# Deeper weight staging in the shared weight pool, with the SBUF budget rebalanced by a smaller dynamic-DMA scratch

A Trainium2 kernel in Tile, reviewed for correctness before it was run.

## The reference

~~~python
import math
import jax, jax.numpy as jnp
from jax import lax
import numpy as np
D_MODEL = 2048
BATCH = 1
SEQ = 512
DEPTH = 1
GRID_W = 64
PLE_DIM = 256
MIX_W = D_MODEL
RWKV_W = MIX_W // 2
NAT_W = MIX_W - RWKV_W
HEAD_SIZE = 64
RWKV_HEADS = RWKV_W // HEAD_SIZE
NAT_HEADS = NAT_W // HEAD_SIZE
DECAY_LORA = 64
ICLR_LORA = 64
N_DIR = 2
NAT_KH = 8
NAT_KW = 16
NORM_EPS = 1e-6
LNX_EPS = 64e-5
DECAY_SCALE = math.exp(-0.5)
O_R = 0
O_K = RWKV_W
O_V = 2 * RWKV_W
O_WD = 3 * RWKV_W
O_AD = O_WD + N_DIR * DECAY_LORA
SHIFT_W = O_AD + N_DIR * ICLR_LORA
O_G_RWKV = SHIFT_W
O_NAT = SHIFT_W + RWKV_W
IN_W = O_NAT + 4 * NAT_W
kernel_name = "hybrid_rwkv7_natten2d_bidir_block"
def rms_norm(x, g):
    xf = x.astype(jnp.float32)
    y = xf * lax.rsqrt(jnp.mean(xf * xf, axis=-1, keepdims=True) + NORM_EPS)
    return (y * g.astype(jnp.float32)).astype(x.dtype)
def centred_shift_mix(z, mu_prev, mu_next):
    prev = jnp.pad(z[:, :-1], ((0, 0), (1, 0), (0, 0)))
    nxt = jnp.pad(z[:, 1:], ((0, 0), (0, 1), (0, 0)))
    return z + mu_prev * (prev - z) + mu_next * (nxt - z)
def wkv7_scan(r, w, k, v, a_vec, b_vec, reverse):
    bsz, _, nh, n = r.shape
    xs = tuple(jnp.moveaxis(t, 1, 0) for t in (r, w, k, v, a_vec, b_vec))
    def step(state, inp):
        r_t, w_t, k_t, v_t, a_t, b_t = inp
        sa = jnp.einsum('bhvk,bhk->bhv', state, a_t)
        state = (state * w_t[:, :, None, :]
                 + sa[..., None] * b_t[:, :, None, :]
                 + v_t[..., None] * k_t[:, :, None, :])
        y = jnp.einsum('bhvk,bhk->bhv', state, r_t)
        return state, y
    s0 = jnp.zeros((bsz, nh, n, n), jnp.float32)
    _, ys = lax.scan(step, s0, xs, reverse=reverse)
    return jnp.moveaxis(ys, 0, 1)
def rwkv7_branch(zs, gate, w0, w2, a0, a2, k_k, k_a, r_k, lnx_w, lnx_b):
    bsz, t_len, _ = zs.shape
    zf = zs.astype(jnp.float32)
    hd = (bsz, t_len, RWKV_HEADS, HEAD_SIZE)
    r = zf[..., O_R:O_K]
    k = zf[..., O_K:O_V]
    v = zf[..., O_V:O_WD]
    wd = zf[..., O_WD:O_AD].reshape(bsz, t_len, N_DIR, DECAY_LORA)
    ad = zf[..., O_AD:SHIFT_W].reshape(bsz, t_len, N_DIR, ICLR_LORA)
    f32 = lambda a: a.astype(jnp.float32)
    decay = jnp.exp(-DECAY_SCALE * jax.nn.sigmoid(
        f32(w0) + jnp.einsum('btdr,drc->btdc', jnp.tanh(wd), f32(w2))))
    iclr = jax.nn.sigmoid(f32(a0) + jnp.einsum('btdr,drc->btdc', ad, f32(a2)))
    kk = (k * f32(k_k)).reshape(hd)
    kk = kk / jnp.maximum(jnp.sqrt(jnp.sum(kk * kk, axis=-1, keepdims=True)), 1e-12)
    k_dir = k[:, :, None, :] * (1.0 + (iclr - 1.0) * f32(k_a))
    rh, vh = r.reshape(hd), v.reshape(hd)
    ys = []
    for d in range(N_DIR):
        ys.append(wkv7_scan(rh, decay[:, :, d].reshape(hd), k_dir[:, :, d].reshape(hd), vh,
                            -kk, kk * iclr[:, :, d].reshape(hd), reverse=(d == 1)))
    y = ys[0] + ys[1]
    mu = jnp.mean(y, axis=-1, keepdims=True)
    var = jnp.mean(jnp.square(y - mu), axis=-1, keepdims=True)
    y = (y - mu) * lax.rsqrt(var + LNX_EPS)
    y = y * f32(lnx_w).reshape(RWKV_HEADS, HEAD_SIZE) + f32(lnx_b).reshape(RWKV_HEADS, HEAD_SIZE)
    bonus = jnp.sum(rh * k.reshape(hd) * f32(r_k), axis=-1, keepdims=True) * vh
    out = (y + bonus).reshape(bsz, t_len, RWKV_W) * jax.nn.silu(gate.astype(jnp.float32))
    return out.astype(zs.dtype)
def nat2d_branch(q, k, v, rpb):
    bsz, t_len, _ = q.shape
    rows = t_len // GRID_W
    kh = min(NAT_KH, rows)
    scale = HEAD_SIZE ** -0.5
    def to_grid(a):
        return a.reshape(bsz, rows, GRID_W, NAT_HEADS, HEAD_SIZE).transpose(0, 3, 1, 2, 4)
    qg, kg, vg = to_grid(q), to_grid(k), to_grid(v)
    row_start = jnp.clip(jnp.arange(rows) - kh // 2, 0, rows - kh)
    cols = jnp.arange(GRID_W)
    col_idx = jnp.clip(cols - NAT_KW // 2, 0, GRID_W - NAT_KW)[:, None] + jnp.arange(NAT_KW)[None, :]
    bias_c = col_idx - cols[:, None] + (NAT_KW - 1)
    def one_row(args):
        r, q_row = args
        rs = row_start[r]
        k_rows = lax.dynamic_slice_in_dim(kg, rs, kh, axis=2)
        v_rows = lax.dynamic_slice_in_dim(vg, rs, kh, axis=2)
        k_nb = k_rows[:, :, :, col_idx]
        v_nb = v_rows[:, :, :, col_idx]
        s = jnp.einsum('bhcd,bhicjd->bhcij', q_row, k_nb).astype(jnp.float32) * scale
        bias_r = rs + jnp.arange(kh) - r + (NAT_KH - 1)
        bias = rpb[:, bias_r[None, :, None], bias_c[:, None, :]]
        s = s + bias.astype(jnp.float32)[None]
        prob = jax.nn.softmax(s.reshape(bsz, NAT_HEADS, GRID_W, kh * NAT_KW), axis=-1)
        prob = prob.reshape(bsz, NAT_HEADS, GRID_W, kh, NAT_KW).astype(q.dtype)
        return jnp.einsum('bhcij,bhicjd->bhcd', prob, v_nb)
    out = lax.map(one_row, (jnp.arange(rows), jnp.moveaxis(qg, 2, 0)))
    return out.transpose(1, 0, 3, 2, 4).reshape(bsz, t_len, NAT_W)
def setup_inputs(seed: int = 0) -> dict:
    key = jax.random.key(seed)
    ks = jax.random.split(key, 24)
    nrm = lambda k, s: jax.random.normal(k, s, jnp.float32)
    return {
        "x": nrm(ks[0], (BATCH, SEQ, D_MODEL)),
        "p": nrm(ks[1], (DEPTH, BATCH, SEQ, PLE_DIM)),
        "norm_mix_g": 1.0 + 0.02 * nrm(ks[2], (DEPTH, D_MODEL)),
        "w_in": nrm(ks[3], (DEPTH, D_MODEL, IN_W)) * D_MODEL ** -0.5,
        "shift_mu_prev": jax.random.uniform(ks[4], (DEPTH, SHIFT_W), jnp.float32, 0.0, 0.5),
        "shift_mu_next": jax.random.uniform(ks[5], (DEPTH, SHIFT_W), jnp.float32, 0.0, 0.5),
        "decay_w0": jax.random.uniform(ks[6], (DEPTH, N_DIR, RWKV_W), jnp.float32, -6.0, 1.0),
        "decay_w2": nrm(ks[7], (DEPTH, N_DIR, DECAY_LORA, RWKV_W)) * 0.5 * DECAY_LORA ** -0.5,
        "iclr_a0": 0.5 * nrm(ks[8], (DEPTH, N_DIR, RWKV_W)),
        "iclr_a2": nrm(ks[9], (DEPTH, N_DIR, ICLR_LORA, RWKV_W)) * 0.5 * ICLR_LORA ** -0.5,
        "k_k": 0.85 + 0.05 * nrm(ks[10], (DEPTH, RWKV_W)),
        "k_a": 1.0 + 0.05 * nrm(ks[11], (DEPTH, RWKV_W)),
        "r_k": 0.1 * nrm(ks[12], (DEPTH, RWKV_HEADS, HEAD_SIZE)),
        "lnx_w": 1.0 + 0.02 * nrm(ks[13], (DEPTH, RWKV_W)),
        "lnx_b": 0.02 * nrm(ks[14], (DEPTH, RWKV_W)),
        "nat_rpb": 0.1 * nrm(ks[15], (DEPTH, NAT_HEADS, 2 * NAT_KH - 1, 2 * NAT_KW - 1)),
        "w_out": nrm(ks[16], (DEPTH, MIX_W, D_MODEL)) * MIX_W ** -0.5,
        "ple_norm_g": 1.0 + 0.02 * nrm(ks[17], (DEPTH, D_MODEL)),
        "w_ple_gate": nrm(ks[18], (DEPTH, D_MODEL, D_MODEL)) * D_MODEL ** -0.5,
        "w_ple_proj": nrm(ks[19], (DEPTH, PLE_DIM, D_MODEL)) * PLE_DIM ** -0.5,
        "final_norm_g": 1.0 + 0.02 * nrm(ks[20], (D_MODEL,)),
    }
def reference(x, p, norm_mix_g, w_in, shift_mu_prev, shift_mu_next, decay_w0, decay_w2,
              iclr_a0, iclr_a2, k_k, k_a, r_k, lnx_w, lnx_b, nat_rpb, w_out,
              ple_norm_g, w_ple_gate, w_ple_proj, final_norm_g):
    h = x
    for i in range(DEPTH):
        hn = rms_norm(h, norm_mix_g[i])
        z = hn @ w_in[i]
        zs = centred_shift_mix(z[..., :SHIFT_W], shift_mu_prev[i], shift_mu_next[i])
        y_a = rwkv7_branch(zs, z[..., O_G_RWKV:O_NAT], decay_w0[i], decay_w2[i],
                           iclr_a0[i], iclr_a2[i], k_k[i], k_a[i], r_k[i], lnx_w[i], lnx_b[i])
        qn = z[..., O_NAT:O_NAT + NAT_W]
        kn = z[..., O_NAT + NAT_W:O_NAT + 2 * NAT_W]
        vn = z[..., O_NAT + 2 * NAT_W:O_NAT + 3 * NAT_W]
        gn = z[..., O_NAT + 3 * NAT_W:O_NAT + 4 * NAT_W]
        y_b = nat2d_branch(qn, kn, vn, nat_rpb[i]) * jax.nn.silu(gn)
        h = h + jnp.concatenate([y_a, y_b], axis=-1) @ w_out[i]
        ple_gate = jax.nn.sigmoid(rms_norm(h, ple_norm_g[i]) @ w_ple_gate[i])
        h = h + (p[i] @ w_ple_proj[i]) * ple_gate
    return rms_norm(h, final_norm_g)
_drawn_inputs = setup_inputs
def setup_inputs(seed=0):
    import zlib
    import numpy as np
    out = dict(_drawn_inputs(seed))
    spreads = {}
    factors = {'norm_mix_g': 3.568,
     'decay_w2': 6.121,
     'k_k': 12.566,
     'lnx_w': 108.544,
     'lnx_b': 113.062,
     'nat_rpb': 27.188,
     'ple_norm_g': 200.0,
     'final_norm_g': 23.833,
     'w_ple_gate': 23.021,
     'p': 5.463,
     'w_ple_proj': 5.467}
    for name, (base, spread) in spreads.items():
        noise = np.random.default_rng([zlib.crc32(name.encode()), seed]).standard_normal(out[name].shape)
        drawn = base * np.exp(spread * noise) if base else spread * noise
        out[name] = __import__('jax').numpy.asarray(drawn.astype(out[name].dtype))
    for name, factor in factors.items():
        out[name] = (out[name] * factor).astype(out[name].dtype)
    return out
~~~

## The kernel before

This version passed the check below.

Parts that the change does not touch are left out, as marked.

~~~python
import math
from contextlib import ExitStack
import concourse.bass as bass
import concourse.tile as tile
from concourse import mybir
from concourse._compat import with_exitstack
F32 = mybir.dt.float32
F32R = mybir.dt.float32r
AF = mybir.ActivationFunctionType
ALU = mybir.AluOpType
PSUM = bass.MemoryType.PSUM
T = 512
D = 2048
KT = 16
NH2 = 8
C = 64
NCH = 8
LAM = math.exp(-0.5)
EPS = 1e-6
LNX_EPS = 64e-5
W_AHEAD = 1500
FIRST = (24, 25, 8)
SUM_AT = (6, 35)
AT2 = (40, 24)
AT3 = (30, 24)
KEEP_AT = 3
P_AHEAD = 200
ORDER = (
    "pa p1:4 c0a c0b:2 c0c:2 c1a c1b:1 c1c:4 p2:1 c2a c2b:2 c2c:3 c3a:1 c3b:1 c3c:4 s0:1 c4a:1 s1:2 c4b "
    "s2:14 c4c s3:1 c5a c5b:1 c5c:3 c6a:1 s4:1 c6b s5:1 c6c s6 c7a s7:1 c7b c7c:4 fa v0:5 v1:1 f0:6 v2:6 "
    "f1:12 m0:14 m1 m2:4 m3:1 na n0:32 q:2 z:16"
)
NAT_ORDER = (
    "np t0:10 t1:14 S0:17 S1:14 S2:14 T0:14 S3:14 T1:14 A0:14 T2:14 A1:13 T3:14 A2:13 A3:14"
)
FILL = {t.partition(":")[0]: int(t.partition(":")[2] or 0) for t in (ORDER + " " + NAT_ORDER).split()}
ORDER, NAT_ORDER = ([t.partition(":")[0] for t in o.split()] for o in (ORDER, NAT_ORDER))
EDGE_FILL = {(-2, "n0"): 69, (-2, "n1"): 4, (-1, "p1"): 22, (-1, "p2"): 7, (-1, "s0"): 14, (-1, "v0"): 1, (-1, "q"):
             5, (-1, "z"): 12, (-1, "s6"): 0, (-1, "s2"): 10, (-1, "s1"): 2, (-1, "m2"): 2, (-1, "v1"): 5, (0, "c1b"):
             0, (0, "c2b"): 3, (6, "q"): 43, (6, "c7b"): 1, (6, "c2b"): 1, (6, "c7c"): 9, (6, "c3a"): 0, (6, "c6c"):
             1, (7, "c4a"): 0, (7, "c4b"): 1, (7, "c4c"): 3, (7, "c5a"): 1, (7, "c6b"): 3, (7, "c6c"): 3, (7, "c7a"):
             1, (7, "c7b"): 1, (7, "c2a"): 1, (7, "c6a"): 2, (7, "c1a"): 3, (7, "c3c"): 1, (7, "c2c"): 4, (100, "t0"):
             31, (100, "T2"): 11, (100, "S1"): 9, (100, "A0"): 19, (100, "S0"): 13, (107, "t0"): 9, (107, "t1"): 9,
             (107, "S0"): 9, (107, "S1"): 9, (107, "S2"): 9, (107, "T0"): 9, (107, "S3"): 9, (107, "T1"): 9, (107,
             "A0"): 9, (107, "T2"): 9, (107, "A1"): 9, (107, "T3"): 9, (107, "A2"): 9, (107, "A3"): 9}
HOP = 200
VEC = {}
_o = 0
for _n, _w in (("g", 16), ("mp", 26), ("mn", 26), ("w0", 16), ("a0", 16), ("k_k", 8), ("k_a", 8),
               ("r_k", 8), ("lnw", 8), ("lnb", 8), ("pleg", 16), ("fg", 16)):
    VEC[_n] = _o
    _o += _w
NVEC = _o
@with_exitstack
def block_kernel(ctx: ExitStack, tc: tile.TileContext, xT, pT, win, wout, wpg, wpp, vec, w2, rpb,
                 cst, natmask, out, dbg=None):
    nc = tc.nc
    dbg = dbg or {}
    def tap(name, ap):
        if name in dbg:
            nc.sync.dma_start(dbg[name], ap)
    const = ctx.enter_context(tc.tile_pool(name="const", bufs=1))
    wpool = ctx.enter_context(tc.tile_pool(name="w", bufs=1))
    xpool = ctx.enter_context(tc.tile_pool(name="xs", bufs=1))
    catd = ctx.enter_context(tc.tile_pool(name="catd", bufs=1, space=bass.MemoryType.DRAM))
    pmm = ctx.enter_context(tc.tile_pool(name="pmm", bufs=3, space=PSUM))
    py = ctx.enter_context(tc.tile_pool(name="py", bufs=1, space=PSUM))
    paux = ctx.enter_context(tc.tile_pool(name="paux", bufs=2, space=PSUM))
    V, A, P, G_, S_ = nc.vector, nc.scalar, nc.tensor, nc.gpsimd, nc.sync
    vt = const.tile([128, NVEC], F32, name="vt")
    S_.dma_start(vt, vec)
    def vc(name, i):
        o = VEC[name] + i
        return vt[:, o:o + 1]
    vd = const.tile([128, 26 + 32 + 16], F32, name="vd")
    c1 = vd[:, 0:26]
    V.tensor_tensor(c1, vt[:, VEC["mp"]:VEC["mp"] + 26], vt[:, VEC["mn"]:VEC["mn"] + 26], ALU.add)
    V.tensor_scalar(c1, c1, -1.0, 1.0, ALU.mult, ALU.add)
    V.tensor_scalar(vd[:, 26:58], vt[:, VEC["w0"]:VEC["w0"] + 32], 0.5, None, ALU.mult)
    V.tensor_scalar(vd[:, 58:66], vt[:, VEC["k_a"]:VEC["k_a"] + 8], 0.5, None, ALU.mult)
    V.tensor_scalar(vd[:, 66:74], vt[:, VEC["k_a"]:VEC["k_a"] + 8], -0.5, 1.0, ALU.mult, ALU.add)
    cb = const.tile([128, 4], F32, name="cb")
    V.memset(cb[:, 0:1], EPS)
    V.memset(cb[:, 1:2], LNX_EPS)
    V.memset(cb[:, 3:4], 1.0)
    def aux(name="aux"):
        return paux.tile([128, 512], F32, name=name, tag="aux")
    def auxc(name="auxc"):
        return paux.tile([128, 512], F32, name=name, tag="auxc")
    def token_sums(ps, o, t):
        for j in range(t.shape[-1] // 128):
            P.matmul(ps[:, o + j:o + j + 1], t[:, j * 128:(j + 1) * 128], cb[:, 3:4], start=True, stop=True)
    def row_rstd(ps, pool, nj=4):
        m, r, t = (pool.tile([128, nj], F32, name=f"rs{i}", tag=f"rs{i}", bufs=1) for i in range(3))
        V.tensor_scalar(m, ps[:, 0:nj], 1.0 / D, EPS, ALU.mult, ALU.add)
        V.scalar_tensor_tensor(m, ps[:, nj:2 * nj], 1.0 / D, m, ALU.mult, ALU.add)
        A.activation(t, m, AF.Sqrt)
        V.reciprocal(r, t)
        V.tensor_tensor(t, r, r, ALU.mult)
        V.scalar_tensor_tensor(t, t, -0.5, m, ALU.mult, ALU.mult)
        V.scalar_tensor_tensor(r, t, 1.5, r, ALU.add, ALU.mult)
        hi, lo = (pool.tile([128, nj, 128], F32R, name=f"rs_{n}", tag=f"rs_{n}", bufs=1) for n in "hl")
        for j in range(nj):
            V.tensor_scalar(hi[:, j, :], ident, r[:, j:j + 1], None, ALU.mult)
            V.scalar_tensor_tensor(lo[:, j, :], ident, r[:, j:j + 1], hi[:, j, :].bitcast(F32), ALU.mult, ALU.subtract)
        return hi.rearrange("p j i -> p (j i)"), lo.rearrange("p j i -> p (j i)")
    def spread(halves):
        ps = aux()
        n = halves[0].shape[-1]
        two_pass(ps[:, 0:n], ones, *halves)
        return ps[:, 0:n]
    def two_pass(ps, lhsT, hi, lo):
        P.matmul(ps, lhsT, hi, start=True, stop=False)
        P.matmul(ps, lhsT, lo, start=False, stop=True)
    def split_weights(src, n):
        wh = wpool.tile([128, n], F32R, name="wh", tag="wh", bufs=3)
        wl = wpool.tile([128, n], F32R, name="wl", tag="wl", bufs=3)
        A.activation(wh, src, AF.Copy)
        G_.tensor_tensor(wl, src, wh.bitcast(F32), ALU.subtract)
        return wh, wl
    def main_steps(ps, wsrc, xh, xl, nk=KT):
        for k0 in range(0, nk, 4):
            kn = min(4, nk - k0)
            with tc.high_priority(W_AHEAD):
                raw = wpool.tile([128, 512], F32, name="wraw", tag="wraw", bufs=2)
                S_.dma_start(raw[:, 0:kn * 128], wsrc[:, k0 * 128:(k0 + kn) * 128])
            for q in range(0, kn, 4):
                qn = min(4, kn - q)
                with tc.high_priority(W_AHEAD):
                    wh, wl = split_weights(raw[:, q * 128:(q + qn) * 128], qn * 128)
                for j in range(qn):
                    yield from one_step(ps, wh, wl, j, xh, xl, k0 + q + j, nk)
    def one_step(ps, wh, wl, j, xh, xl, kt, nk):
        sl = slice(j * 128, (j + 1) * 128)
        P.matmul(ps, wh[:, sl], xh[kt], start=(kt == 0), stop=False)
        yield
        P.matmul(ps, wh[:, sl], xl[kt], start=False, stop=False)
        yield
        P.matmul(ps, wl[:, sl], xh[kt], start=False, stop=(kt == nk - 1))
        yield
    def mm_tile():
        return pmm.tile([128, 512], F32, name="mm", tag="mm")
    def main(wsrc, xh, xl, nk=KT, ps=None, at=None, call=None):
        ps = mm_tile() if ps is None else ps
        for n, _ in enumerate(main_steps(ps, wsrc, xh, xl, nk)):
            if n == at:
                call()
        return ps
    def proj(col):
        if col == FIRST[2]:
            return first[2]
        ps = mm_tile()
        yield from main_steps(ps, win[col], xh, xl)
        return ps
    class Stream:
        def __init__(self, items):
            self.items, self.cur, self.res, self.lim = items, 0, {}, 4
        def pump(self, n=1):
            while n > 0 and self.cur < self.lim:
                key, gen = self.items[self.cur]
                try:
                    next(gen)
                    n -= 1
                except StopIteration as e:
                    self.res[key] = e.value
                    self.cur += 1
        def need(self, *key):
            self.lim = max(self.lim, 1 + next(i for i, (k, _) in enumerate(self.items) if k == key))
            while key not in self.res:
                self.pump()
            return self.res[key]
    def step(gen, it, key):
        stream.pump(EDGE_FILL.get((it, key), FILL.get(key, 0)))
        try:
            next(gen)
        except StopIteration as e:
            return e.value
    rstdb = const.tile([128, T], F32, name="rstdb")
    xh = [xpool.tile([128, T], F32R, name=f"xh{k}") for k in range(KT)]
    xl = [xpool.tile([128, T], F32R, name=f"xl{k}") for k in range(KT)]
    ct_ = const.tile([128, 4, 128], F32, name="cst")
    ident, mask = ct_[:, 0, :], ct_[:, 1, :]
    mk1, mg1 = ct_[:, 2, 0:64], (ct_[:, 2, 64:128], ct_[:, 3, 0:64])
    cr = const.tile([128, 3, 128], F32R, name="cr")
    bones, cent, ones = (cr[:, i, :] for i in range(3))
    def triple(tiles, wsrc, ah, al, k0, kn=4):
        held = []
        for ps, w in zip(tiles, wsrc):
            with tc.high_priority(W_AHEAD):
                raw = wpool.tile([128, 512], F32, name="wraw", tag="wraw", bufs=2)
                S_.dma_start(raw, w[:, k0 * 128:(k0 + 4) * 128])
                held.append(split_weights(raw, 512))
            for j in range(kn):
                yield from one_step(ps, *held[-1], j, ah, al, k0 + j, KT)
        return held
    with tc.tile_pool(name="xin", bufs=1) as xin, tc.manual_schedule(engines={P.engine}):
        xr = [xin.tile([128, T], F32, name=f"xr{k}") for k in range(KT)]
        acc = [xin.tile([128, T], F32, name=f"acc{i}") for i in range(2)]
        first = [auxc(), auxc(), mm_tile()]
        def split_x(k0):
            for kt in range(k0, k0 + 4):
                S_.dma_start(xr[kt], xT[:, kt, :])
                A.activation(xh[kt], xr[kt], AF.Copy, scale=vc("g", kt))
                V.scalar_tensor_tensor(xl[kt], xr[kt], vc("g", kt), xh[kt].bitcast(F32), ALU.mult, ALU.subtract)
        def squares(k0):
            for kt in range(k0, k0 + 4):
                i = kt % 2
                if kt < 2:
                    A.activation(acc[i], xr[kt], AF.Square)
                else:
                    sq = xin.tile([128, T], F32, name="sq", tag=f"sq{i}", bufs=2)
                    (V.tensor_tensor(sq, xr[kt], xr[kt], ALU.mult) if i else A.activation(sq, xr[kt], AF.Square))
                    (V if i else G_).tensor_tensor(acc[i], acc[i], sq, ALU.add)
        def group(k0):
            return triple(first, [win[c] for c in FIRST], xh, xl, k0)
        for k0 in range(0, KT - 4, 4):
            split_x(k0)
            for _ in group(k0):
                pass
            if k0:
                squares(k0 - 4)
        split_x(KT - 4)
        S_.dma_start(ct_, cst[:, 0:4, :])
        c3 = xin.tile([128, 3, 128], F32, name="c3")
        S_.dma_start(c3, cst[:, 4:7, :])
        squares(KT - 8)
        squares(KT - 4)
        V.tensor_copy(cr, c3)
        for n, _ in enumerate(group(KT - 4)):
            if n == SUM_AT[0]:
                sums = aux()
                for i in range(2):
                    token_sums(sums, 4 * i, acc[i])
                halves = row_rstd(sums, xin)
            if n == SUM_AT[1]:
                V.tensor_copy(rstdb, spread(halves))
    cats = [None] * KT
    fps = ExitStack()
    fp = fps.enter_context(tc.tile_pool(name="fp", bufs=1, side="right"))
    def f2(name):
        return fp.tile([128, T], F32, name=name, tag=name, bufs=1 if name in ("zraw", "sg") else 2)
    rw = ExitStack()
    sp = rw.enter_context(tc.tile_pool(name="rw", bufs=1, side="right"))
    mult = sp.tile([128, NCH, C + 1], mybir.dt.bfloat16, name="mult")
    V.memset(mult, 1.0)
    V.memset(mult[:, :, 0:1], 0.0)
    multf = mult.rearrange("p c i -> p (c i)")
    def b2(name, bufs):
        return sp.tile([128, T], F32, name=name, tag=name, bufs=bufs)
    def shift_mix(ps, ci, dst):
        z = f2("zraw")
        V.tensor_tensor(z, ps, rstdb, ALU.mult)
        A.activation(dst, z, AF.Copy, scale=c1[:, ci:ci + 1])
        V.scalar_tensor_tensor(dst[:, 1:T], z[:, 0:T - 1], vc("mp", ci), dst[:, 1:T], ALU.mult, ALU.add)
        V.scalar_tensor_tensor(dst[:, 0:T - 1], z[:, 1:T], vc("mn", ci), dst[:, 0:T - 1], ALU.mult, ALU.add)
    lora = sp.tile([128, 2, 2, T], F32R, name="lora")
    def lora_inputs(i):
        if True:
            src = b2("tq", 2)
            shift_mix(first[i], 24 + i, src)
            if i == 0:
                A.activation(src, src, AF.Tanh)
            lo = sp.tile([128, T], F32R, name="llo", tag=("mt", "uv")[i], bufs=1)
            for d in range(2):
                rows, oth = slice(64 * d, 64 * d + 64), slice(64 - 64 * d, 128 - 64 * d)
                A.activation(lora[rows, i, d, :], src[rows], AF.Copy)
                V.tensor_tensor(lo[rows], src[rows], lora[rows, i, d, :].bitcast(F32), ALU.subtract)
                A.activation(lora[oth, i, d, :], lo[rows], AF.Copy)
    zero = const.tile([1, 128], F32R, name="zero")
    V.tensor_scalar(zero, ident[0:1, :], 0.0, None, ALU.mult)
    def chv(ap):
        return ap.rearrange("p (c i) -> p c i", i=C)
    def dirv(ap, d):
        return chv(ap if d == 0 else ap[:, ::-1])
    lnb9 = const.tile([128, 1], F32, name="lnb9")
    V.memset(lnb9, float(9 * math.log(2.0)))
    def frontx(name, ci):
        dst = f2(name)
        shift_mix((yield from proj(ci)), ci, dst)
        return dst
    def gate(col):
        gps = (yield from proj(col))
        gh = f2("zraw")
        V.scalar_tensor_tensor(gh, gps, 0.5, rstdb, ALU.mult, ALU.mult)
        sg = f2("sg")
        A.activation(sg, gh, AF.Tanh)
        V.scalar_tensor_tensor(sg, sg, 1.0, gh, ALU.add, ALU.mult)
        return sg
    def normal(ct):
        k = stream.need("k", ct)
        kk = b2("kk", 1)
        A.activation(kk, k, AF.Copy, scale=vc("k_k", ct))
        sa = sp.tile([128, 2 * T], F32, name="sa", tag="m1", bufs=2)
        sl = sp.tile([128, 2 * T], F32R, name="sl", tag="m1", bufs=2)
        sh = sp.tile([128, 2 * T], F32R, name="sh", tag="t12", bufs=1)
        bon = b2("bon", 2)
        for parts in ((0,), (1,)) if ct == 0 else ((0, 1),):
            halves, sums = [], []
            for i in parts:
                sq, hi, lo = (t[:, i * T:(i + 1) * T] for t in (sa, sh, sl))
                if i == 0:
                    A.activation(sq, kk, AF.Square)
                else:
                    r = stream.need("r", ct)
                    V.scalar_tensor_tensor(sq, r, vc("r_k", ct), k, ALU.mult, ALU.mult)
                A.activation(hi, sq, AF.Copy)
                (V if ct == 0 else G_).tensor_tensor(lo, sq, hi.bitcast(F32), ALU.subtract)
                halves.append((hi, lo))
            yield
            for h in halves:
                sums.append(aux())
                two_pass(sums[-1], bones, *h)
            if 0 in parts:
                tq = b2("tq", 2)
                V.tensor_scalar(tq, sums[0], 1e-24, None, ALU.max)
            if 1 in parts and ct:
                V.tensor_tensor(bon, sums[-1], stream.need("v", ct), ALU.mult)
            elif 1 in parts:
                A.activation(bon, sums[-1], AF.Copy)
            if 0 in parts:
                A.activation(tq, tq, AF.Ln, scale=float(2 ** 18))
                A.activation(tq, tq, AF.Exp, scale=-0.5, bias=lnb9)
                V.tensor_tensor(kk, kk, tq, ALU.mult)
                tap(f"kk{ct}", kk)
        return k, r, kk, bon
    def prepare(ct, k, r, kk, bon):
        w2r = sp.tile([128, 2, 2, 128], F32, name="w2r", tag="t3", bufs=1)
        S_.dma_start(w2r[0:64], w2[ct])
        S_.dma_start(w2r[64:128], w2[ct])
        w2s = sp.tile([128, 16, C], F32R, name="w2s", tag="ga", bufs=1).rearrange("p u i -> p (u i)")
        w2h = w2s[:, 0:512].rearrange("p (d i o) -> p d i o", d=2, i=2)
        w2l = w2s[:, 512:768].rearrange("p (i o) -> p i o", i=2)
        A.activation(w2h, w2r, AF.Copy)
        for d in range(2):
            rows = slice(64 * d, 64 * d + 64)
            G_.tensor_tensor(w2l[rows], w2r[rows, d], w2h[rows, d].bitcast(F32), ALU.subtract)
        kx = sp.tile([128, 2, NCH, 3, C], F32, name="kx", tag="kx", bufs=2)
        rx = kx[:, :, :, 1, :]
        pc = sp.tile([128, 2, NCH], F32, name="pc", tag="pc", bufs=2)
        m1s = []
        for d in range(2):
# ... lines 342 to 344 left out
            for i in range(2):
                ps = aux()
                P.matmul(ps, w2h[:, d, i, :], lora[:, i, d, :], start=True, stop=False)
                P.matmul(ps, w2l[rows, i, :], lora[rows, i, d, :], start=False, stop=True)
                lps.append(ps)
            lw, la = lps
            t12 = sp.tile([128, 2, NCH, C + 1], F32, name="t12", tag="t12", bufs=1)
# ... lines 352 to 374 left out
            m1 = sp.tile([128, NCH, 128], F32, name="m1", tag="m1", bufs=2)
# ... lines 376 to 384 left out
        ga = sp.tile([128, 16, C], F32, name="ga", tag="ga", bufs=1)
        gr = sp.tile([128, 2, 2, NCH, C], F32, name="gr", tag="gr", bufs=2)
# ... lines 387 to 404 left out
        td = sp.tile([128, 32, 32], F32, name="td", tag="td", bufs=1)
# ... lines 406 to 415 left out
    def stage(ct, m1s, kx, rx, pc, bon, td, ga, gr):
# ... lines 417 to 419 left out
        uv = sp.tile([128, NCH, 2, 2, C], F32, name="uv", tag="uv", bufs=1)
# ... lines 421 to 442 left out
        mt = sp.tile([128, 2, NCH, 128], F32, name="mt", tag="mt", bufs=1)
# ... lines 444 to 451 left out
    def solve(ct, m1s, kx, rx, pc, bon, td, ga, gr, mt, uv):
        xn = sp.tile([128, 2 * NCH * (C + 1)], F32, name="xn", tag="t12", bufs=1)[:, 0:1024].rearrange(
# ... lines 454 to 465 left out
        xt = sp.tile([128, 16, 2, 32], F32, name="xt", tag="xt", bufs=1)
# ... lines 467 to 480 left out
    def chain(ct, kx, rx, mt, gr, uv, pc, xt):
        y = py.tile([128, T], F32, name="y", tag="y")
        P.matmul(y, zero, lora[0:1, 0, 0, :], start=True, stop=False)
        hrs = (slice(0, 64), slice(64, 128))
        for c in range(NCH):
# ... lines 486 to 492 left out
            wt = sp.tile([128, 2, C], F32, name="wt", tag="wt", bufs=1)
            with tc.high_priority(HOP):
                V.tensor_copy(wt.rearrange("p d i -> p (d i)"), wps[:, 0:128])
            if c:
                for d in range(2):
                    for h, hr in enumerate(hrs):
                        P.matmul(y[hr, o[d]], uv[hr, c, h, d, :], rx[hr, d, c, :], start=False, stop=False)
                if c < NCH - 1:
                    sps = sp.tile([128, 2, C], F32, name="stp", tag="stp", bufs=1)
# ... lines 502 to 526 left out
            for d in range(2):
                for h, hr in enumerate(hrs):
                    P.matmul(y[hr, o[d]], uv[:, c, h, d, :], gr[:, h, d, c, :], start=False, stop=(c == NCH - 1 and d == 1))
            if c < NCH - 1:
                yield
        return y
    def finish(ct, y, bon):
        cat = bon
        scr = sp.tile([128, 2, T], F32R, name="scr", tag="mt", bufs=1)
# ... lines 536 to 554 left out
        cats[ct] = catd.tile([128, T], F32, name=f"cat{ct}")
# ... lines 556 to 581 left out
    GRP = {"c": "CH", "n": "NO", "p": "PR", "s": "PR", "v": "ST", "m": "ST", "q": "SO", "z": "SO", "f": "FI"}
    def drive(it, order, make):
        gens, vals, seen = {}, {}, dict.fromkeys(order, False)
        seen.setdefault('f1', True)
        stream.lim = max(stream.lim, 4 * it + 10)
# ... lines 587 to 617 left out
    catb = ctx.enter_context(tc.tile_pool(name="catb", bufs=1))
    cain = ctx.enter_context(tc.tile_pool(name="cain", bufs=1))
    nat = ExitStack()
    sp = nat.enter_context(tc.tile_pool(name="nat", bufs=1, side="right", reuse_waits="tile"))
    nm = sp.tile([128, 3, 2, 8, 16], F32, name="nm")
    S_.dma_start(nm, natmask)
    pairs = [None] * NH2
    HR = (slice(0, 64), slice(64, 128))
    def natten(hp):
        q, k, vf = (stream.need(n, hp) for n in ("nq", "nk", "nv"))
        v = sp.tile([128, 7, 8, 16], F32, name="nv", tag="nv", bufs=1)
# ... lines 629 to 632 left out
        texts = sp.tile([128, 2, 8, 63], F32, name="text", tag="text", bufs=2)
# ... lines 634 to 636 left out
        kl = sp.tile([128, T], F32R, name="kl", tag="kl", bufs=1)
        ql = sp.tile([128, T], F32R, name="ql", tag="ql", bufs=1)
        for h, hr in enumerate(HR):
            a = sp.tile([128, T], F32R, name="qs", tag=f"qs{h}", bufs=1)
            b = sp.tile([128, T], F32R, name="ks", tag=f"ks{h}", bufs=1)
# ... lines 642 to 650 left out
            bm = sp.tile([128, 3, 2, 8, 16], F32, name="bm", tag="bm", bufs=2)
# ... lines 652 to 657 left out
        vtok = sp.tile([128, 7, 128], F32, name="vtok", tag="vtok", bufs=2)
# ... lines 659 to 664 left out
        def scores(i):
# ... lines 666 to 669 left out
            s = sp.tile([128, 2, 256], F32, name="s", tag="s", bufs=3)
            mx, nmx, sm, rs = (sp.tile([128, 2], F32, name=n, tag=n, bufs=3) for n in ("mx", "nmx", "sm", "rsm"))
            for b, qb, qc in qbs:
                w = (0, 8, 24, 32)[qb]
                near = lambda t: grid(t)[:, :, w:w + 32].rearrange("p r (g c) -> p g r c", g=2)
                P.matmul(sps[:, b, :], qs[h][:, qc], near(ks[h]), start=True, stop=False)
                P.matmul(sps[:, b, :], qs[h][hr, qc], near(kl)[hr], start=False, stop=True)
            for b, qb, _ in qbs:
                V.tensor_tensor_reduce(out=s[:, b, :], in0=sps[:, b, :],
# ... lines 679 to 687 left out
        def turn(i):
# ... lines 689 to 691 left out
            pt = sp.tile([128, 512], F32, name="pt", tag="pt", bufs=2)
# ... lines 693 to 701 left out
        for key in NAT_ORDER[1:]:
            yield
            n = int(key[1])
            if key == "t0":
                ops = py.tile([128, T], F32, name="no", tag="y")
# ... lines 707 to 710 left out
        if hp % 2 == 0:
            pairs[4 + hp // 2] = catb.tile([128, 2, T], F32, name=f"cat{8 + hp}", tag=f"pair{4 + hp // 2}")
# ... lines 713 to 719 left out
    def split_cat(kt):
        src = pairs[kt // 2][:, kt % 2, :]
        a = xpool.tile([128, T], F32R, name=f"ch{kt}", tag=f"xh{kt}")
        b = xpool.tile([128, T], F32R, name=f"cl{kt}", tag=f"xl{kt}")
# ... lines 724 to 736 left out
    for hp in range(NH2):
        if hp == 2:
            for i in range(4):
                pairs[i] = cain.tile([128, 2, T], F32, name=f"cain{i}", tag=f"pair{i}")
# ... lines 741 to 750 left out
    ph = ctx.enter_context(tc.tile_pool(name="ph", bufs=1))
    sp = ph
    pph = sp.tile([128, 2, T], F32R, name="pph")
    ppl = sp.tile([128, 2, T], F32R, name="ppl")
    for i in range(2):
        ppt = sp.tile([128, T], F32, name="ppt", tag="t2", bufs=3)
# ... lines 757 to 759 left out
    def acc_square(accs, h, ct):
# ... lines 761 to 763 left out
        else:
            sq = sp.tile([128, T], F32, name="sq2", tag="t2", bufs=3)
# ... lines 766 to 768 left out
    acc2 = [sp.tile([128, T], F32, name=f"acc{i}", tag=f"acc{i}", bufs=1) for i in range(2)]
    for ct in range(KT):
        xr = sp.tile([128, T], F32, name="xr2", tag="t2", bufs=3)
# ... lines 772 to 778 left out
        if ct % 2 == 0:
            pairs[ct // 2] = (cain if ct < 8 else catb).tile([128, 2, T], F32, name=f"h{ct}", tag=f"pair{ct // 2}")
# ... lines 781 to 783 left out
        a = sp.tile([128, T], F32R, name=f"hh{ct}")
        b = sp.tile([128, T], F32R, name=f"hl{ct}")
# ... lines 786 to 791 left out
    rstd2 = const.tile([128, T], F32, name="rstd2", tag="rstdb")
    def t2(name):
        return sp.tile([128, T], F32, name=name, tag="t2", bufs=3)
    def gated(ct, gps, pps, o, z, sg):
        V.tensor_tensor(z[:, o], gps, rstd2[:, o], ALU.mult)
        A.activation(sg[:, o], z[:, o], AF.Sigmoid)
        V.tensor_tensor(z[:, o], sg[:, o], pps[:, o], ALU.mult)
        V.tensor_tensor(hs[ct][:, o], hs[ct][:, o], z[:, o], ALU.add)
    acc3 = sp.tile([128, T], F32, name="acc3", tag="acc0", bufs=1)
    pp = [pph[:, i, :] for i in range(2)], [ppl[:, i, :] for i in range(2)]
    every = slice(0, T)
    def rstd_start():
        sums = aux()
        for i in range(2):
            token_sums(sums, 4 * i, acc2[i])
        early.append(row_rstd(sums, sp))
    def rstd_end():
        V.tensor_copy(rstd2, spread(early[0]))
    def evac(ct, pps, gps):
        z = t2("zg")
        gated(ct, gps, pps, every, z, z)
        if ct == 0:
            A.activation(acc3, hs[ct], AF.Square)
        else:
            sq = t2("sq3")
            A.activation(sq, hs[ct], AF.Square)
            V.tensor_tensor(acc3, acc3, sq, ALU.add)
        A.activation(hs[ct], hs[ct], AF.Copy, scale=vc("fg", ct))
    tail = (KT - 2, KT - 1)
    kept = {}
    def keep(ct, k0):
        n = 4 * (ct - tail[0]) + k0 // 4
        raw = xpool.tile([128, T], F32, name="kraw", tag=f"xh{8 + n}")
        S_.dma_start(raw, wpg[ct][:, k0 * 128:(k0 + 4) * 128])
        wh = xpool.tile([128, T], F32R, name="kh", tag=f"xh{n}")
        wl = xpool.tile([128, T], F32R, name="kl", tag=f"xl{n}")
        A.activation(wh, raw, AF.Copy)
        G_.tensor_tensor(wl, raw, wh.bitcast(F32), ALU.subtract)
        kept[ct, k0] = wh, wl
    def part(ct, o, at, call):
        ps = mm_tile()[:, 0:T // 2]
        n = 0
        for kt in range(KT):
            for _ in one_step(ps, *kept[ct, kt // 4 * 4], kt % 4, {kt: hh[kt][:, o]}, {kt: hl[kt][:, o]}, kt, KT):
                if n == at:
                    call()
                n += 1
        return ps
    praw = []
    def project(ct):
        if ct % 2 == 0:
            praw.append(xpool.tile([128, 2, 256], F32, name="praw", tag=f"xl{8 + ct // 2}"))
            S_.dma_start(praw[-1], wpp[ct:ct + 2].rearrange("c p k -> p c k"))
        with tc.high_priority(P_AHEAD):
            wh, wl = split_weights(praw[ct // 2][:, ct % 2, :], 256)
        ps = auxc()
        for i in range(2):
            for _ in one_step(ps, wh, wl, i, pp[0], pp[1], i, 2):
                pass
        return ps
    early, queue = [], []
    for ct in range(KT - 2):
        if KEEP_AT <= ct < KEEP_AT + 8:
            keep(tail[(ct - KEEP_AT) // 4], (ct - KEEP_AT) % 4 * 4)
        pps = project(ct)
        at, call = ((AT2[0], rstd_start), (AT2[1], rstd_end))[ct] if ct < 2 else (None, None)
        queue.append((ct, pps, main(wpg[ct], hh, hl, at=at, call=call)))
        while ct and queue:
            evac(*queue.pop(0))
    halves = (slice(0, T // 2), slice(T // 2, T))
    z, sg, sq = t2("zg"), sp.tile([128, T], F32, name="sg3", tag="acc1", bufs=1), t2("sq3")
    parts, rows, last_p = [], [], {}
    def last_sums():
        sums, o = aux(), halves[len(parts)]
        token_sums(sums, 0, acc3[:, o])
        token_sums(sums, 2, sq[:, o])
        parts.append(row_rstd(sums, sp, 2))
    def last_rows():
        rows.append(spread(parts[len(rows)]))
    def last_out(i):
        r = rows[i]
        if i == 0:
            rcopy = sp.tile([128, T // 2], F32, name="rcopy", tag="rcopy")
            A.activation(rcopy, r, AF.Copy)
            r = rcopy
        o = halves[i]
        for j, hp in enumerate(pairs):
            eng = V if i or j % 2 == 0 else G_
            eng.tensor_tensor(hp[:, :, o], hp[:, :, o], r[:, None, :].to_broadcast([128, 2, T // 2]), ALU.mult)
            S_.dma_start(out[2 * j:2 * j + 2, :, o].rearrange("c p t -> p c t"), hp[:, :, o])
    for i, o in enumerate(halves):
        for ct in tail:
            if i == 0:
                last_p[ct] = project(ct)
            at, call = ((AT3[0], last_sums), (AT3[1], last_rows))[ct - tail[0]] if i else (None, None)
            gps = part(ct, o, at, call)
            gated(ct, gps, last_p[ct], o, z, sg)
            V.tensor_tensor(sq[:, o], hs[ct][:, o], hs[ct][:, o], ALU.mult)
            if ct == tail[0]:
                V.tensor_tensor(acc3[:, o], acc3[:, o], sq[:, o], ALU.add)
            A.activation(hs[ct][:, o], hs[ct][:, o], AF.Copy, scale=vc("fg", ct))
    A.activation(cb[:, 2:3], sg[:, T - 1:T], AF.Sqrt)
    last_out(0)
    last_sums()
    last_rows()
    last_out(1)
    hand.close()
def _constants():
    import numpy as np
    i = np.arange(128)
    blk = (i[:, None] // 64 == i[None, :] // 64).astype(np.float32)
    j, q = i[:, None] % 64, i[None, :64] % 64
    mask = np.concatenate([j < q, j <= q], axis=1)
    anti, upper, low = j + q <= 63, j >= q, i[:, None] < 64
    back = np.concatenate([j + q > 63, np.where(low, anti, upper)], axis=1)
    back2 = np.concatenate([np.where(low, upper, anti), anti], axis=1)
    eye = np.eye(128, dtype=np.float32)
    cst = np.stack([eye, mask, back, back2, blk, eye - blk / 64, np.ones((128, 128))], axis=1).astype(np.float32)
    nm = np.zeros((128, 3, 2, 8, 16), np.float32)
    for kd, (c0, w) in enumerate(((0, 0), (16, 8), (48, 32))):
        qc = c0 + np.arange(16)
        start = np.clip(qc - 8, 0, 48)
        kc = w + np.arange(32)
        ok = (kc[None] >= start[:, None]) & (kc[None] < start[:, None] + 16)
        m = np.where(ok, 0.0, -1e30).astype(np.float32).reshape(16, 2, 1, 16)
        nm[:, kd] = np.tile(np.broadcast_to(m, (16, 2, 8, 16)), (8, 1, 1, 1))
    return np.ascontiguousarray(cst), nm
def _layout(inputs):
    import numpy as np
    a = {n: np.asarray(v) for n, v in inputs.items()}
    wtile = lambda w: np.ascontiguousarray(
        w.reshape(w.shape[0] // 128, 128, w.shape[1] // 128, 128).transpose(2, 1, 0, 3).reshape(
            w.shape[1] // 128, 128, -1))
    rows = lambda x: np.ascontiguousarray(x.T.reshape(x.shape[1] // 128, 128, T).transpose(1, 0, 2))
    col = lambda v: v.reshape(-1, 128).T
    vec = np.concatenate([col(a[n]) for n in ("norm_mix_g", "shift_mu_prev", "shift_mu_next", "decay_w0", "iclr_a0",
                                              "k_k", "k_a", "r_k", "lnx_w", "lnx_b", "ple_norm_g", "final_norm_g")],
                         axis=1)
    lora = lambda w: w[0].reshape(2, 64, 8, 128).transpose(2, 1, 0, 3)
    cst, nm = _constants()
    return {
        "xT": rows(a["x"][0]), "pT": rows(a["p"][0, 0]), "win": wtile(a["w_in"][0]), "wout": wtile(a["w_out"][0]),
        "wpg": wtile(a["w_ple_gate"][0]), "wpp": wtile(a["w_ple_proj"][0]), "vec": np.ascontiguousarray(vec),
        "w2": np.ascontiguousarray(np.stack([lora(a["decay_w2"]), lora(a["iclr_a2"])], axis=3)),
        "rpb": np.pad(np.pad(a["nat_rpb"][0], ((0, 0), (0, 0), (16, 16)))[:, ::-1, ::-1].reshape(16, 945),
                      ((0, 0), (0, 15))), "cst": cst, "natmask": nm,
    }
def kernel(**inputs):
    import numpy as np
    import concourse.bacc as bacc
    from concourse.bass_utils import run_bass_kernel_spmd
    nc = bacc.Bacc("TRN2", target_bir_lowering=False, num_devices=1)
    arrays, args = {}, {}
    for n, v in _layout(inputs).items():
        arrays[f"in_{n}_dram"] = v
        args[n] = nc.dram_tensor(f"in_{n}_dram", v.shape, mybir.dt.from_np(v.dtype), kind="ExternalInput").ap()
    args["out"] = nc.dram_tensor("out_0_dram", (KT, 128, T), F32, kind="ExternalOutput").ap()
    with tile.TileContext(nc) as tc:
        block_kernel(tc, **args)
    r = run_bass_kernel_spmd(nc, [arrays], core_ids=[0])
    got = r.results[0]["out_0_dram"]
    return np.ascontiguousarray(got.reshape(D, T).T).reshape(1, T, D)
~~~

## The change

The change lets the weight pipeline run further ahead of TensorE. The split tiles `wh` and `wl` get six slots each instead of three, and the raw load tile `wraw` gets three instead of two. The SBUF for this comes from the descriptor scratch: `dynamic_dma_scratch_size=1024` shrinks a region that the kernel's sync-queue DMAs do not use. The arithmetic and the order of the matmuls stay as they were.

~~~diff
--- before.py
+++ after.py
@@ -112,18 +112,18 @@
     def two_pass(ps, lhsT, hi, lo):
         P.matmul(ps, lhsT, hi, start=True, stop=False)
         P.matmul(ps, lhsT, lo, start=False, stop=True)
     def split_weights(src, n):
-        wh = wpool.tile([128, n], F32R, name="wh", tag="wh", bufs=3)
-        wl = wpool.tile([128, n], F32R, name="wl", tag="wl", bufs=3)
+        wh = wpool.tile([128, n], F32R, name="wh", tag="wh", bufs=6)
+        wl = wpool.tile([128, n], F32R, name="wl", tag="wl", bufs=6)
         A.activation(wh, src, AF.Copy)
         G_.tensor_tensor(wl, src, wh.bitcast(F32), ALU.subtract)
         return wh, wl
     def main_steps(ps, wsrc, xh, xl, nk=KT):
         for k0 in range(0, nk, 4):
             kn = min(4, nk - k0)
             with tc.high_priority(W_AHEAD):
-                raw = wpool.tile([128, 512], F32, name="wraw", tag="wraw", bufs=2)
+                raw = wpool.tile([128, 512], F32, name="wraw", tag="wraw", bufs=3)
                 S_.dma_start(raw[:, 0:kn * 128], wsrc[:, k0 * 128:(k0 + kn) * 128])
             for q in range(0, kn, 4):
                 qn = min(4, kn - q)
                 with tc.high_priority(W_AHEAD):
@@ -186,9 +186,9 @@
     def triple(tiles, wsrc, ah, al, k0, kn=4):
         held = []
         for ps, w in zip(tiles, wsrc):
             with tc.high_priority(W_AHEAD):
-                raw = wpool.tile([128, 512], F32, name="wraw", tag="wraw", bufs=2)
+                raw = wpool.tile([128, 512], F32, name="wraw", tag="wraw", bufs=3)
                 S_.dma_start(raw, w[:, k0 * 128:(k0 + 4) * 128])
                 held.append(split_weights(raw, 512))
             for j in range(kn):
                 yield from one_step(ps, *held[-1], j, ah, al, k0 + j, KT)
@@ -939,9 +939,9 @@
 def kernel(**inputs):
     import numpy as np
     import concourse.bacc as bacc
     from concourse.bass_utils import run_bass_kernel_spmd
-    nc = bacc.Bacc("TRN2", target_bir_lowering=False, num_devices=1)
+    nc = bacc.Bacc("TRN2", target_bir_lowering=False, num_devices=1, dynamic_dma_scratch_size=1024)
     arrays, args = {}, {}
     for n, v in _layout(inputs).items():
         arrays[f"in_{n}_dram"] = v
         args[n] = nc.dram_tensor(f"in_{n}_dram", v.shape, mybir.dt.from_np(v.dtype), kind="ExternalInput").ap()
~~~

## The check

The check is the build for the chip, then a run in the instruction-level simulator with its race detector on. The run must end, and the outputs must be finite and agree with the reference within bounds. The ways it can end:

A. it passes
B. a data race: two accesses to the same memory (SBUF, PSUM or DRAM) that nothing orders, a PSUM bank conflict among them
C. a semaphore race: a wait that different increments can meet, or an increment or clear that is not ordered with a wait and can change what the wait sees
D. deadlock or hang: instructions wait on each other for ever, whether the build finds the cycle, the simulator stops, or the run times out
E. NaN or inf turns up in an output or on the way
F. wrong values: finite, but they differ from the reference by more than the check allows
G. a read of memory that was never written or still holds another tile's data, or an access out of bounds
H. the build refuses the kernel: no space, an operand or instruction that the hardware rules do not allow, or a check of the builder such as low-precision accumulation
I. the chip stops the program with an error

## The review, before the run

**SBUF space (greatest risk).** A `[128, 512]` F32 or F32R tile takes 2 KiB per partition. `wh` and `wl` gain three slots each, which is 12 KiB, and `wraw` gains one, which is 2 KiB. The weight pool grows from 16 to 30 KiB.

The Trainium skill's SBUF page gives 224 KiB active on trn2, less 16 KiB of descriptor scratch. If the new argument is bytes per partition, 1024 in place of 16384 frees 15 KiB. The net change is 1 KiB of extra room in every phase, because `wpool` is open throughout.

The phases are tight, so this matters.
- RWKV phase: constants about 7, weights 30, `xh`/`xl` 64, `fp` about 16, `rw` about 104 (`kx` 24, `gr` 16, `lora`, `m1`, `uv` and `mt` 8 each). That is about 221 of 223 KiB; before it was about 207 of 208.
- PLE phase: constants 7, weights 30, `xpool` 64, `catb` plus `cain` 32, `ph` about 87. That is about 220 of 223 KiB.
- The opening `xin` phase is about 150 KiB, and the NAT phase is near 199 even with `fp` still open.

The old scratch could not have held these pools, so the constructor argument carries the change. It deserves the least trust: its unit, any minimum, and whether the allocator follows it.

**Who uses the scratch.** The scratch holds SWDGE descriptor rings, written when GpSimd issues a DMA. Every DMA shown is `S_.dma_start` (or `nc.sync` in `tap`), which is HWDGE and keeps no ring in SBUF. The visible GpSimd work is `tensor_tensor`. There is no cast, accumulate or indirect transfer among the visible DMAs that would force SWDGE. A GpSimd DMA in an omitted line would be the exception.

**Weight slot reuse.** The sync DMA writes `raw`. ScalarE reads it in `A.activation(wh, src, AF.Copy)`, and GpSimd reads it with `wh` in `G_.tensor_tensor(wl, src, ...)`. TensorE reads `wh` and `wl` in `one_step`. Tile tracks all of these, and a slot returns only after its last reader. `triple` uses `held[-1]` at once, so at most three groups are live per call; six slots are ample.

Both declarations of `wraw` were changed to `bufs=3`, so the shared tag stays consistent. `project` takes `[128, 256]` tiles from the same `wh`/`wl` tags, which fit the 2 KiB slots.

**Deadlock.** TensorE follows code order under the manual schedule shown, and weight tiles are first written in that same order. Slot n+6 waits for the matmuls of group n, which precede it in TensorE's order. Extra slots only remove waits on the weight slots. The `project` splits run at `P_AHEAD` and the main splits at `W_AHEAD`, but order within the tag prevents overtaking. Nothing that frees a weight slot waits on the weight slot of group n+6.

**Pool overlap.** Against each other, the left-side pools above `wpool` and the right-side pools shift by about 1 KiB if the room grows as computed. Overlaps of `xin` with `rw`, of `rw` with `catb`/`cain`, and of `nat` with `ph` shift by only about 1 KiB. Those reuses keep Tile's release waits, from earlier to later code.

**PSUM.** No PSUM pool, tag or matmul flag changed. Each accumulation of `one_step` still starts at `kt == 0` and stops on the last `wl` product. Bank ordering remains Tile's.

**Semaphores.** There are none by hand; Tile generates them for the additional transfers in flight.

**Uninitialised reads.** `main_steps` loads `kn * 128` columns and splits exactly those. `triple` loads and splits 512. No new unwritten column is read.

**Numerics.** The hi/lo split and the three products per k-tile are unchanged, as is the summation order. Values should match the version that passed.

Chances: A 88%, B 1%, C 1%, D 3%, E 0.5%, F 1%, G 1%, H 4%, I 0.5%.

Forecast: A

## The result

The version passed the check. It also gave the right result on a Trainium2 chip.

## Which parts matter

Each of these was run through the same check:

- the change without its part at lines 116 to 117 (from `wh = wpool.tile([128, n], F32R, name="wh", tag="wh", bufs=3)`) of the kernel before: passed the check
- the change without its part at lines 125 to 125 (from `raw = wpool.tile([128, 512], F32, name="wraw", tag="wraw", bufs=2)`) of the kernel before: was refused by the build ("AssertionError: In a pool, same tags must have the same bufs, align_bytes and offset, but bufs 2 != 3 or align_bytes 32 != 32 or offset None != None for wraw /   line 162, in pump: next(gen) /   line 279, in frontx: shift_mix((yield from proj(ci)), ci, dst)")
- the change without its part at lines 190 to 190 (from `raw = wpool.tile([128, 512], F32, name="wraw", tag="wraw", bufs=2)`) of the kernel before: was refused by the build ("AssertionError: In a pool, same tags must have the same bufs, align_bytes and offset, but bufs 3 != 2 or align_bytes 32 != 32 or offset None != None for wraw /   line 162, in pump: next(gen) /   line 279, in frontx: shift_mix((yield from proj(ci)), ci, dst)")

## Why

**Two sites, one tag.** The tag `wraw` is declared in `main_steps` and again in `triple`. The change sets `bufs=3` at both. With either edit left out, the build refuses the kernel: "In a pool, same tags must have the same bufs", with "bufs 2 != 3" when `main_steps` keeps 2 and "bufs 3 != 2" when `triple` keeps 2.

Both refusals come from `pump`, through `proj` called in `frontx`. That fits the code order: `triple` runs first, in the `xin` block, and the first `main_steps` call meets a tag that already exists. `wh` and `wl` have one declaration each, in `split_weights`, so one edit covers every caller. The `[128, 256]` tiles that `project` asks for share those slots, which are sized to the largest tile of the tag.

**Slot reuse.** The sync DMA fills `raw`. `A.activation(wh, src, AF.Copy)` and `G_.tensor_tensor(wl, src, wh.bitcast(F32), ALU.subtract)` then read it. `one_step` reads `wh` and `wl` on TensorE. All accesses go through pool tiles, so the framework gives a slot back only after its last reader.

With six slots, in code order, the matmuls of group n stand before the split of group n+6. The split is the waiter and the earlier matmuls are the holder. With three slots the same split would already have waited for a later group's matmuls, so the larger count removes waits on these slots and adds none on them. Leaving the `wh`/`wl` part out also passed, so the depths three and six both hold with `wraw` at three.

**Space.** A 512-column tile of 4-byte elements is 2 KiB per partition. The pool was 3 + 3 + 2 slots, 16 KiB, and is now 6 + 6 + 3 slots, 30 KiB. That the whole layout fits is settled by the build. Without the `wh`/`wl` part the pool is 18 KiB.

What made the room is less certain. `dynamic_dma_scratch_size=1024` plausibly shrinks the 16 KiB descriptor carveout that the Trainium skill's SBUF page describes. No run left that argument out, so neither its necessity nor its unit is measured.

**The smaller scratch.** The carveout serves descriptor rings that GpSimd writes for its own DMAs. Every DMA printed is issued as `S_.dma_start`, or as `nc.sync.dma_start` in `tap`, and those do not use the rings. The printed work on GpSimd is `tensor_tensor`. A GpSimd DMA with more descriptors than the reduced ring holds would be the slip here; that is not run.

**Numbers.** The loads still cover what is read: `main_steps` loads `kn * 128` columns and splits those, and `triple` loads and splits 512. `one_step` keeps its three products, its `start=(kt == 0)` and its `stop=(kt == nk - 1)`. No PSUM tile, matmul or flag changed, and the matmuls into one PSUM tile stay ordered by their dependencies, so no sum is taken in another order. The pass and the right result on the chip agree with this.

**Not settled.** The runs do not show how many KiB remain free, whether the old scratch size would have refused the kernel, or how much time the deeper staging saves.

## On a chip

A simulator pass leaves open whether the real descriptor rings fit the reduced scratch; the code printed issues its DMAs from the sync queue, and the Trainium skill's DMA page says hardware-generated descriptors have no ring in SBUF. Whether the simulator models that scratch is not shown. Here the chip run also gave the right result.

## The review in hindsight

The forecast was right. Its deciding steps were the slot-reuse argument and the observation that the printed DMAs need no descriptor ring. The line "Both declarations of `wraw` were changed to `bufs=3`, so the shared tag stays consistent" proved to be a real constraint: each edit left out alone was refused by the build.

Two statements were stronger than their support. "The old scratch could not have held these pools" rests on estimated phase totals, and no run left the constructor argument out. "TensorE follows code order under the manual schedule shown" goes beyond the print: the one printed `tc.manual_schedule(engines={P.engine})` belongs to the `with` block of `xin`, and most weight groups come after it. Whether the `hand` closed at the end holds another such schedule lies in lines left out. The conclusion does not need it, because tiles of one tag are first written in code order and the extra slots add no wait on a weight slot.

## What to carry to other kernels

When the buffer count of a tag changes, find every `tile()` call that uses that tag in that pool and change them together; a mismatch is refused at build. Count the added KiB per partition against the pools open at the same time. If DMA scratch is cut to make room, check that the DMAs are issued from the sync or scalar queues, since only GpSimd-issued ones use rings in SBUF.
